# A change to a kernel

A Trainium2 kernel in Tile. Each change is traced through the code before it is run; then its result is given, and at the end why.

## The inputs

From the reference program:

~~~python
D_MODEL = 1024
BATCH = 1
SEQ = 1024
DEPTH = 1
D_RNN = D_MODEL
RNN_HEADS = 8
RNN_BLOCK = D_RNN // RNN_HEADS
RNN_CONV = 4
RG_C = 8.0
ATT_HEADS = 8
HEAD_DIM = 128
ATT_WIDTH = ATT_HEADS * HEAD_DIM
Q_BLOCK = 128
D_FF = 3 * D_MODEL
FFN_CONV = 3
EPS = 1e-6
IN_SPLITS = (D_RNN, D_RNN, ATT_WIDTH, ATT_WIDTH, ATT_WIDTH, D_MODEL, D_MODEL)
D_IN = sum(IN_SPLITS)
kernel_name = "hybrid_rglru_stickbreak_adaln_convffn"
_drawn_inputs = setup_inputs
def setup_inputs(seed: int = 0) -> dict:
    key = jax.random.key(seed)
    ks = jax.random.split(key, 24)
    n = jax.random.normal
    L, D = DEPTH, D_MODEL
    u = jax.random.uniform(ks[10], (L, D_RNN), minval=0.9, maxval=0.999)
    a0 = u ** (1.0 / RG_C)
    lam = jnp.log(a0) - jnp.log1p(-a0)
    return {
        "x": n(ks[0], (BATCH, SEQ, D), jnp.float32),
        "c": n(ks[1], (BATCH, D), jnp.float32),
        "ada_w": n(ks[2], (L, D, 6 * D), jnp.float32) * (0.5 * D ** -0.5),
        "ada_b": n(ks[3], (L, 6 * D), jnp.float32) * 0.01,
        "norm1_g": 1.0 + 0.05 * n(ks[4], (L, D), jnp.float32),
        "w_in": n(ks[5], (L, D, D_IN), jnp.float32) * D ** -0.5,
        "conv_w": n(ks[6], (L, RNN_CONV, D_RNN), jnp.float32) * RNN_CONV ** -0.5,
        "conv_b": n(ks[7], (L, D_RNN), jnp.float32) * 0.01,
        "rg_wa": n(ks[8], (L, RNN_HEADS, RNN_BLOCK, RNN_BLOCK), jnp.float32) * RNN_BLOCK ** -0.5,
        "rg_ba": n(ks[9], (L, D_RNN), jnp.float32) * 0.01,
        "rg_wx": n(ks[11], (L, RNN_HEADS, RNN_BLOCK, RNN_BLOCK), jnp.float32) * RNN_BLOCK ** -0.5,
        "rg_bx": n(ks[12], (L, D_RNN), jnp.float32) * 0.01,
        "rg_lambda": lam.astype(jnp.float32),
        "q_norm_g": 1.0 + 0.05 * n(ks[13], (L, HEAD_DIM), jnp.float32),
        "k_norm_g": 1.0 + 0.05 * n(ks[14], (L, HEAD_DIM), jnp.float32),
        "w_out": n(ks[15], (L, D, D), jnp.float32) * D ** -0.5,
        "norm2_g": 1.0 + 0.05 * n(ks[16], (L, D), jnp.float32),
        "ffn_up": n(ks[17], (L, D, 2 * D_FF), jnp.float32) * D ** -0.5,
        "ffn_conv_w": n(ks[18], (L, FFN_CONV, 2 * D_FF), jnp.float32) * FFN_CONV ** -0.5,
        "ffn_conv_b": n(ks[19], (L, 2 * D_FF), jnp.float32) * 0.01,
        "ffn_down": n(ks[20], (L, D_FF, D), jnp.float32) * D_FF ** -0.5,
    }
def setup_inputs(seed=0):
    import zlib
    import numpy as np
    out = dict(_drawn_inputs(seed))
    spreads = {}
    factors = {'ada_b': 2.856,
     'conv_b': 5.451,
     'rg_ba': 64.0,
     'rg_bx': 25.317,
     'q_norm_g': 8.0,
     'k_norm_g': 8.0,
     'ffn_conv_b': 8.0}
    for name, (base, spread) in spreads.items():
        noise = np.random.default_rng([zlib.crc32(name.encode()), seed]).standard_normal(out[name].shape)
        drawn = base * np.exp(spread * noise) if base else spread * noise
        out[name] = __import__('jax').numpy.asarray(drawn.astype(out[name].dtype))
    for name, factor in factors.items():
        out[name] = (out[name] * factor).astype(out[name].dtype)
    return out
~~~

## The kernel

This version passes the check below. Parts that the changes do not touch are left out, as marked.

~~~python
import math
from contextlib import ExitStack
import concourse.bass as bass
import concourse.tile as tile
from concourse import mybir
from concourse._compat import with_exitstack
from concourse.masks import make_identity
F32 = mybir.dt.float32
F32R = mybir.dt.float32r
I32 = mybir.dt.int32
BF16 = mybir.dt.bfloat16
AF = mybir.ActivationFunctionType
ALU = mybir.AluOpType
P = 128
S = 1024
D = 1024
NB = D // P
H2 = 512
HEADS = 8
DFF = 3072
NF = DFF // P
GRP = 6
EPS = 1e-6
RG_C = 8.0
COLS = [("g1", 8), ("cb", 8), ("ba", 8), ("bx", 8), ("lam", 8), ("g2", 8), ("gq", 1), ("gk", 1), ("cw", 32),
        ("ab", 48), ("fb", 48), ("fw", 144)]
RAWS = {"R": 3, "Q": 2, "a": 1, "d": 2}
AHEAD = 2000
@with_exitstack
def trunk(ctx, tc, x, x_t, c, cols, ada_t, w_in, rg_w, w_out, ffn_up, ffn_down, out):
# ... lines 31 to 34 left out
    tt = nc.vector.tensor_tensor
    stt = nc.vector.scalar_tensor_tensor
    tsc = nc.vector.tensor_scalar
    cst = ctx.enter_context(tc.tile_pool(name="cst", bufs=1))
    A = ctx.enter_context(tc.tile_pool(name="A", bufs=32))
    B = ctx.enter_context(tc.tile_pool(name="B", bufs=8))
    W = ctx.enter_context(tc.tile_pool(name="W", bufs=2))
    def atile(name):
        return A.tile([P, H2], F32R, tag="a", name=name)
    def btile(name):
        return B.tile([P, S], F32, tag="b", name=name)
    def lo_of(out_, full, hi_):
        return tt(out=out_, in0=full, in1=hi_.bitcast(F32), op=ALU.subtract)
    ident = cst.tile([P, P], F32, name="ident")
    make_identity(nc, ident)
    sel = W.tile([P, 4, P], F32, tag="raw", name="sel").rearrange("p k m -> p (k m)")[:, :256].rearrange("p (a b) -> p a b", a=16)
# ... lines 51 to 53 left out
    selr = cst.tile([P, 16, 16], F32R, name="selr")
    nc.vector.tensor_copy(selr, sel)
    par = cst.tile([P, sum(k for _, k in COLS)], F32, name="par")
    nc.sync.dma_start(par, cols)
    mod = cst.tile([P, 48], F32, name="mod")
# ... lines 59 to 62 left out
    def col(name, j=0, k=1):
        return par[:, first[name] + j:first[name] + j + k]
    one = ExitStack()
    pp = one.enter_context(tc.tile_pool(name="m1p", bufs=1, space=bass.MemoryType.PSUM))
    cb = one.enter_context(tc.tile_pool(name="cb", bufs=1)).tile([P, D], F32, name="cb")
    gqs = cst.tile([P, 1], F32, name="gqs")
    def rsqrt(pool, src, p, n, scale, name):
        size = P if p < P else n
        m, r, t = (pool.tile([P, size], F32, tag=f"rs_{k}", name=f"{name}{k}", bufs=1)[:p, :n] for k in "mrt")
        y = pool.tile([P, size], I32, tag="rs_y", name=name + "y", bufs=1)[:p, :n]
# ... lines 73 to 76 left out
        for _ in range(3):
# ... lines 78 to 82 left out
    s1 = cst.tile([P, NB], F32, name="s1")
    s2 = cst.tile([P, NB], F32, name="s2")
    sp8 = cst.tile([P, NB], F32, name="sp8")
    nsp8 = cst.tile([P, NB], F32, name="nsp8")
    def wsplit(w, j, n, name, ahead=AHEAD, lo_eng=None):
        kk = 4 // n
        parts = []
        with tc.high_priority(offset=ahead):
            for i in range(NB // kk):
                raw = W.tile([P, kk, n * P], F32, tag="raw", name=f"{name}r{i}", bufs=2)
                for b in range(n):
                    nc.sync.dma_start(raw[:, :, b * P:(b + 1) * P], w[j + b, :, kk * i:kk * i + kk, :])
                wh = W.tile([P, kk, n * P], F32R, tag="wh", name=f"{name}h{i}", bufs=4)
                wl = W.tile([P, kk, n * P], F32R, tag="wl", name=f"{name}l{i}", bufs=4)
# ... lines 97 to 100 left out
    def dot(t, n):
        stt(out=t, in0=t, scalar=1.0, in1=cb, op0=ALU.mult, op1=ALU.mult, accum_out=mod[:, n:n + 1])
    def modulate(t, n):
        dot(t, n)
        tt(out=mod[:, n:n + 1], in0=mod[:, n:n + 1], in1=col("ab", n), op=ALU.add)
    def halves(t, hf):
        return t[:, hf * H2:(hf + 1) * H2]
    def gemm(acc, parts, hi, lo, hfs, ks=range(NB)):
        for k in ks:
            wh, wl = parts[k // 4]
            for i, (w, r) in enumerate(((wh, hi), (wh, lo), (wl, hi))):
                for hf in hfs:
                    mm(acc[hf], w[:, k % 4], r[k][hf], start=(k == 0 and i == 0), stop=(k == NB - 1 and i == 2))
    def in_turn(F, tag, name, dt, n_w, n_f, count={}):
        n = count[tag] = count.get(tag, -1) + 1
        if n % (n_w + n_f) < n_w:
            return W.tile([P, H2], dt, tag=tag, name=name, bufs=n_w)
        return F.tile([P, H2], dt, tag=tag, name=name, bufs=n_f)
    def split(full, h_, l_):
        nc.scalar.copy(h_, full)
        lo_of(l_, full, h_)
    def blk(t):
        return t.rearrange("p (k m) -> p k m", k=4)
    class Seven:
        def __init__(self, nf, early, piece, kept, bank, rest_bank, steps):
            self.nf, self.n_early, self.piece, self.kept = nf, early, piece, kept
            self.bank, self.rest_bank, self.steps = bank, rest_bank, steps
            self.ups, self.ys, self.raw, self.banks_of, self.begun, self.begun_early = {}, {}, {}, {}, {}, {}
            self.Bm = {n: ([None] * 4, [None] * 4) for n in range(1, 8)}
            self.F, self.es_bufs, self.count, self.stay = None, 3, {}, ()
        def part_tiles(self, f, n):
            if n == 5:
                return [self.F.tile([P, H2], F32R, tag=f"x1{a}", name=f"u{a}{f}_5", bufs=2) for a in "hl"]
            return [in_turn(self.F, f"w{a}", f"u{a}{f}_{n}", F32R, 4, 1, self.count) for a in "hl"]
        def parts_of(self, f, n, key, tiles=None):
            h_, l_ = tiles or self.part_tiles(f, n)
            split(self.raw[f, key], h_, l_)
            self.ups[f, n] = h_, l_
        def raw_tile(self, key, name):
            if key == "W":
                return W.tile([P, H2], F32, tag="raw", name=name, bufs=2)
            return self.F.tile([P, H2], F32, tag=f"raw{key}", name=name, bufs=RAWS[key])
        def early_load(self, f, n, key):
            self.raw[f, n] = self.raw_tile(key, f"e{n}_{f}")
            nc.sync.dma_start(blk(self.raw[f, n]), self.piece(f, 0, n - 1))
        def load(self, f, key, row, half):
            self.raw[f, key] = self.raw_tile(key, f"{key}{f}")
            nc.sync.dma_start(blk(self.raw[f, key]), self.piece(f, row, half))
        def add(self, f, key, row, half):
            nc.gpsimd.dma_start(blk(self.raw[f, key]), self.piece(f, row, half), accum_op=ALU.add)
        def x1(self, f):
            self.parts_of(f, 5, "R")
            self.add(f, "R", 0, 0)
        def x2(self, f):
            self.parts_of(f, 6, "R")
            self.add(f, "R", 0, 1)
        def x3(self, f):
            self.parts_of(f, 7, "Q")
        def x4(self, f):
            self.parts_of(f, 3, "R")
        def a11(self, f):
            self.parts_of(f, 1, "Q")
            self.add(f, "Q", 1, 0)
        def a12(self, f):
            self.parts_of(f, 2, "a")
        def a22(self, f):
            self.parts_of(f, 4, "d")
        def load_r(self, f):
            self.load(f, "R", 1, 0)
            self.add(f, "R", 1, 1)
        def load_q(self, f):
            self.load(f, "Q", 0, 0)
            if f < self.n_early:
                self.add(f, "Q", 1, 0)
        def load_a(self, f):
            if f >= self.n_early:
                self.load(f, "a", 0, 1)
        def load_d(self, f):
            self.load(f, "d", 1, 1)
        def load_yg(self, f):
            if f < self.n_early:
                self.begun_early[f] = btile(f"yg{f}")
                nc.sync.dma_start(self.begun_early[f], self.kept[f])
        def product(self, bank, f, n, first, last, ks=range(4)):
            w = self.ups[f, n] if ks[-1] < 3 else self.ups.pop((f, n))
            for k in ks:
                cols_ = slice(k * P, (k + 1) * P)
                for i, (a, b) in enumerate(((0, 0), (0, 1), (1, 0))):
                    mm(bank, w[a][:, cols_], self.Bm[n][b][k], start=(first and k == 0 and i == 0),
                       stop=(last and k == 3 and i == 2), skip_group_check=True)
        def plus_parts(self, dst, src, n, i, op):
            for part in self.Bm[n]:
                tt(out=dst, in0=src, in1=part[i].bitcast(F32), op=op)
                src = dst
        def keep(self, n, i, full, tile_):
            self.Bm[n][0][i], self.Bm[n][1][i] = tile_(f"b{n}h{i}"), tile_(f"b{n}l{i}")
            split(full, self.Bm[n][0][i], self.Bm[n][1][i])
        def begin(self, f):
            if f >= self.nf:
                return
            bx = self.bank(f"bx{f}")
            if f < self.n_early:
                yg = self.begun_early.pop(f)
                self.product(bx, f, 6, True, False)
                if f in self.stay:
                    yv = btile(f"yv{f}")
                else:
                    yv = self.F.tile([P, S], F32, tag="es", name=f"yv{f}", bufs=self.es_bufs)
                tt(out=halves(yv, 0), in0=bx, in1=halves(yg, 1), op=ALU.add)
            else:
                yg, yv = btile(f"yg{f}"), None
                self.product(bx, f, 1, True, False)
                nc.scalar.copy(halves(yg, 1), bx)
            self.begun[f] = bx, yg, yv
        def up(self, f, extra={}):
            early_n = self.n_early
            is_early = f < early_n
# ... lines 218 to 230 left out
            else:
# ... lines 232 to 241 left out
                todo[4] = todo[4] + [(self.load_d, f + 1)]
            def total(dst, bank):
                if is_early:
                    tt(out=dst, in0=bank, in1=p1, op=ALU.add)
                else:
                    nc.scalar.copy(dst, bank)
# ... lines 248 to 281 left out
    ab1 = cst.tile([P, NB], F32, name="ab1")
    nc.vector.tensor_scalar_add(ab1, col("ab", 8, 8), 1.0)
    ada_rows = ada_t.rearrange("(n p) k -> n p k", p=P)
    def load_modulation(j):
        sc, sh = (F1.tile([P, D], F32, tag="es", name=f"ada{n}", bufs=4) for n in (8 + j, j))
        nc.sync.dma_start(sc, ada_rows[8 + j])
        nc.sync.dma_start(sh, ada_rows[j])
        return sc, sh
    def scale_shift(j, sc, sh):
        dot(sc, 8 + j)
        dot(sh, j)
        stt(out=s1[:, j:j + 1], in0=mod[:, 8 + j:9 + j], scalar=ab1[:, j:j + 1], in1=col("g1", j),
            op0=ALU.add, op1=ALU.mult)
        tt(out=mod[:, j:j + 1], in0=mod[:, j:j + 1], in1=col("ab", j), op=ALU.add)
    dram = ctx.enter_context(tc.tile_pool(name="dr", bufs=1, space=bass.MemoryType.DRAM))
    ybd = dram.tile([HEADS, P, S], F32, name="ybd")
    gbd = dram.tile([HEADS, P, S], F32, name="gbd")
    gad = dram.tile([HEADS, P, S], F32, name="gad")
    gts = dram.tile([2, D], F32, name="gts")
    rkd = dram.tile([HEADS, S], F32, name="rkd")
    x2d = dram.tile([NB, P, D], F32, name="x2d")
    b12d = dram.tile([4, P, H2], F32, name="b12d")
    yed = dram.tile([NF, P, S], F32, name="yed")
    td = dram.tile([NF, P, S], F32, name="td")
    ss = cst.tile([P, NB], F32, name="ss")
    begin_ = ExitStack()
    H1 = begin_.enter_context(tc.tile_pool(name="H1", bufs=24))
    F1 = begin_.enter_context(tc.tile_pool(name="F1", bufs=1))
    def h1tile(name, dt=F32R):
        return H1.tile([P, H2], dt, tag="h", name=name)
    def etile(name, dt=F32):
        return F1.tile([P, H2], dt, tag="e", name=name, bufs=3)
    def first_bank(name, count=[-1]):
        count[0] += 1
        return pp.tile([P, H2], F32, tag=("acc", "z", "tp")[count[0] % 3], name=name, bufs=2)
    def transposed(name, hf, j, count=[-1]):
        count[0] += 1
        px = pp.tile([P, H2], F32, tag=("st", "py")[count[0] % 2], name=name, bufs=1)
        for u in range(4):
            nc.tensor.transpose(px[:, u * P:(u + 1) * P], xr[4 * hf + u][:, j * P:(j + 1) * P], ident)
        return px
    def gate_steps(f):
        def finish(row):
            comp, h = PAIRS[f][row]
            y = gates.ys[f][row]
            if f in gates.stay:
                first_kq[comp, h] = y
                return
            act(y, y, AF.Sigmoid)
            nc.sync.dma_start((gbd if comp == 6 else gad)[h], y)
        return [[lambda: finish(0)], [lambda: finish(1)], [], [], []]
    PAIRS = ([((6, h), (6, h + 1)) for h in range(0, HEADS, 2)] + [((5, h), (5, h + 1)) for h in range(4, HEADS, 2)]
             + [((3, h), (2, h)) for h in range(2)])
    NP = len(PAIRS)
    first_kq = {}
    def pair_piece(f, row, half):
        comp, h = PAIRS[f][row]
        return w_in[comp * NB + h, :, 4 * half:4 * half + 4, :]
    gates = Seven(NP, NP, pair_piece, yed, first_bank, None, gate_steps)
    gates.stay = (NP - 2, NP - 1)
    gates.F, gates.es_bufs = F1, 4
    first_w = []
    turns1 = ([(f, 1) for f in range(5)] + [(f, 2) for f in range(5)]
              + [(5, 1), (6, 1), (5, 2), (7, 1), (6, 2), (7, 2)])
    raw_of = "WWRRRQQddWWdWdWd"
    with tc.manual_schedule():
        xr = [btile(f"xr{t}") for t in range(NB)]
        for k in range(4):
            for part, a in ((0, "h"), (1, "l")):
                gates.Bm[7][part][k] = atile(f"b7{a}{k}")
        ada, hn, hn1, loaded = {}, {}, {}, [0]
        def weights(n):
            for _ in range(n):
                gates.early_load(*turns1[loaded[0]], raw_of[loaded[0]])
                loaded[0] += 1
        def parts(q):
            f, n = turns1[q]
            gates.parts_of(f, n, n, (h1tile(f"uh{f}_1"), h1tile(f"ul{f}_1")) if n == 1 and f < 6 else None)
        def load_x(t):
            nc.sync.dma_start(xr[t], x[t * P:(t + 1) * P, :])
        def load_mod(j):
            if j < NB:
                ada[j] = load_modulation(j)
        def squares(t):
            junk = F1.tile([P, D], BF16, tag="x1h", name=f"junk1_{t}", bufs=2)
            act(junk, xr[t], AF.Square, accum_out=ss[:, t:t + 1])
        def norm(hf):
            ts = range(4 * hf, 4 * hf + 4)
            r = rsqrt(F1, ss[:, 4 * hf:4 * hf + 4], P, 4, 1.0 / D, f"r1_{hf}")
            for i, t in enumerate(ts):
                if i % 2:
                    act(xr[t], xr[t], AF.Identity, scale=r[:, i:i + 1])
                else:
                    tsc(out=xr[t], in0=xr[t], scalar1=r[:, i:i + 1], scalar2=None, op0=ALU.mult)
        def modulated(px, j, *dsts):
            for dst in dsts:
                act(dst, px, AF.Identity, bias=mod[:, j:j + 1], scale=s1[:, j:j + 1])
        def channels(j):
            px = transposed(f"px{j}_0", 0, j)
            n, i = (1, j) if j < 4 else (2, j - 4)
            for part, a in ((0, "h"), (1, "l")):
                gates.Bm[n][part][i] = atile(f"b{n}{a}{i}")
            hn[j] = etile(f"hn{j}")
            modulated(px, j, gates.Bm[n][0][i], hn[j])
            lo_of(gates.Bm[n][1][i], hn.pop(j), gates.Bm[n][0][i])
        def early(f, n, ks=range(4)):
            if n == 1 and ks[0] == 0:
                gates.banks_of[f] = first_bank(f"e{f}")
            bank = gates.banks_of[f]
            gates.product(bank, f, n, n == 1, n == 2, ks)
            if ks[-1] == 3:
                es = etile(f"es{f}_{n}")
                nc.scalar.copy(es, bank)
                nc.sync.dma_start(halves(yed[f], 2 - n), es)
        def second_half(i):
            modulated(transposed(f"px{i}_1", 1, i), i, b12[i])
            nc.sync.dma_start(b12d[i], b12[i])
            modulated(transposed(f"px{4 + i}_1", 1, 4 + i), 4 + i, b22[i])
            t3[i] = etile(f"t3_{i}")
            tt(out=t3[i], in0=b12[i], in1=b22[i], op=ALU.subtract)
            gates.plus_parts(t2s[i], t3[i], 1, i, ALU.subtract)
            stt(out=b12[i], in0=t2s[i], scalar=-1.0, in1=b22[i], op0=ALU.mult, op1=ALU.subtract)
            split(t3[i], gates.Bm[7][0][i], gates.Bm[7][1][i])
        def t4(i):
            t4s[i] = t2s[i] if i < 3 else etile("t4_3")
            gates.plus_parts(t4s[i], t2s[i], 2, i, ALU.add)
        def keep(n, i):
            src, tile_ = {6: (t2s, h1tile), 5: (b12, h1tile), 3: (b22, atile), 4: (t4s, h1tile)}[n]
            gates.keep(n, i, src[i], tile_)
        after = [[(0, 1, (0,)), (1, 1, (0,))],
                 [(0, 1, (1,)), (1, 1, (1,)), (2, 1, (0, 1)), (3, 1, (0, 1))],
                 [(0, 1, (2,)), (1, 1, (2,)), (2, 1, (2,)), (3, 1, (2,)), (4, 1, (0, 1, 2))],
                 [(f, 1, (3,)) for f in range(5)],
                 [(0, 2, (0,)), (1, 2, (0,)), (2, 2, (0,))],
                 [(0, 2, (1,)), (1, 2, (1,)), (2, 2, (1,)), (3, 2, (0, 1)), (4, 2, (0, 1))],
                 [(f, 2, (2,)) for f in range(5)], [(f, 2, (3,)) for f in range(5)]]
        splits = [(2, 3), (4,), (5, 6), (7,), (8, 9), (10,), (), (11, 12)]
        fetch = {0: [lambda: load_mod(2), lambda: weights(3)], 1: [lambda: load_mod(3), lambda: weights(2)],
                 2: [lambda: load_mod(4), lambda: weights(1)], 3: [lambda: load_mod(5), lambda: load_x(4), lambda: weights(2)],
                 4: [lambda: load_mod(6), lambda: load_x(5), lambda: load_x(6)],
                 5: [lambda: load_mod(7), lambda: load_x(7), lambda: gates.load_r(0)],
                 6: [lambda: weights(1), lambda: gates.load_q(0)], 7: [lambda: weights(2), lambda: gates.load_r(1)]}
        nc.sync.dma_start(cb, c.broadcast_to((P, D)))
        load_mod(0)
        for t in range(4):
            load_x(t)
        weights(2)
        load_mod(1)
        weights(2)
        scale_shift(0, *ada.pop(0))
        for t in range(4):
            squares(t)
        norm(0)
        parts(0)
        channels(0)
        parts(1)
        scale_shift(1, *ada.pop(1))
        channels(1)
        for j in range(NB):
            for do in fetch[j]:
                do()
            for q in splits[j]:
                parts(q)
            for f, n, ks in after[j]:
                early(f, n, ks)
            if j + 2 < NB:
                scale_shift(j + 2, *ada.pop(j + 2))
                channels(j + 2)
            if j == 5:
                for t in range(4, NB):
                    squares(t)
            if j == 6:
                norm(1)
        b22, b12, t2s = ([h1tile(f"n{n}_{i}", F32) for i in range(4)] for n in (22, 12, 2))
        t3, t4s = [None] * 4, [None] * 4
        plan = {0: [lambda: weights(1), lambda: gates.x1(0), lambda: gates.load_d(0)], 1: [lambda: gates.load_q(1), lambda: gates.load_yg(0)],
                2: [lambda: gates.x3(0)], 3: [lambda: gates.load_r(2)],
                4: [lambda: gates.x2(0)] + [lambda i=i: keep(6, i) for i in range(4)] + [lambda: gates.x1(1)],
                5: [lambda: gates.load_yg(1), lambda: keep(5, 0), lambda: keep(5, 1)]}
        for s_ in range(6):
            early(*turns1[10 + s_])
            if s_ < 4:
                second_half(s_)
            if 13 + s_ < len(turns1):
                parts(13 + s_)
            for do in plan[s_]:
                do()
        gates.begin(0)
        for i in range(4):
            keep(3, i)
        gates.up(0, {1: [lambda: keep(5, 2), lambda: keep(5, 3), lambda: t4(0)],
                     2: [lambda: t4(1), lambda: t4(2), lambda: keep(4, 0)], 3: [lambda: t4(3), lambda: keep(4, 1), lambda: keep(4, 2), lambda: keep(4, 3)]})
        for f in range(1, NP - 1):
            gates.up(f)
        b12r, v_raw = [None] * 4, []
        def load_b12(i):
            b12r[i] = gates.raw_tile("RRQQ"[i], f"b12r{i}")
            nc.sync.dma_start(b12r[i], b12d[i])
        def keep_b12(i):
            gates.Bm[7][0][i], gates.Bm[7][1][i] = atile(f"b12h{i}"), atile(f"b12l{i}")
            split(b12r[i], gates.Bm[7][0][i], gates.Bm[7][1][i])
        def first_load(i):
            v_raw.append(W.tile([P, 2, 2 * P], F32, tag="raw", name=f"wv0r{i}", bufs=2))
            for b in range(2):
                nc.sync.dma_start(v_raw[-1][:, :, b * P:(b + 1) * P], w_in[4 * NB + b, :, 2 * i:2 * i + 2, :])
        def first_part(i):
            first_w.append(tuple(W.tile([P, 2, 2 * P], F32R, tag=f"w{a}", name=f"wv0{a}{i}", bufs=4) for a in "hl"))
            split(v_raw[i], *first_w[i])
        gates.up(NP - 1, {1: [lambda: first_load(0), lambda: load_b12(0), lambda: load_b12(1), lambda: first_load(1)],
                          2: [lambda: load_b12(2), lambda: load_b12(3), lambda: keep_b12(0), lambda: first_part(0), lambda: first_load(2)],
                          4: [lambda: first_part(1), lambda: first_load(3), lambda: keep_b12(1), lambda: keep_b12(2)],
                          5: [lambda: keep_b12(3), lambda: first_part(2), lambda: first_part(3)]})
        for do in sum(gate_steps(NP - 1), []):
            do()
    hi = [[gates.Bm[1][0][k], gates.Bm[7][0][k]] for k in range(4)] + [[gates.Bm[2][0][k], gates.Bm[3][0][k]] for k in range(4)]
    lo = [[gates.Bm[1][1][k], gates.Bm[7][1][k]] for k in range(4)] + [[gates.Bm[2][1][k], gates.Bm[3][1][k]] for k in range(4)]
    begin_.close()
    m1 = one.enter_context(tc.tile_pool(name="m1", bufs=1, reuse_waits="tile"))
    lam = col("lam", 0, 8)
    tu = cst.tile([P, NB], F32, name="tu")
    ts_ = cst.tile([P, NB], F32, name="ts_")
    tz = cst.tile([P, NB], F32, name="tz")
# ... lines 504 to 507 left out
    tt(out=ts_, in0=ts_, in1=tu, op=ALU.mult)
    tt(out=tz, in0=ts_, in1=ts_, op=ALU.mult)
    nc.vector.memset(tu, 1.0 / 17)
    for m in (15, 13, 11, 9, 7, 5, 3, 1):
        tt(out=tu, in0=tu, in1=tz, op=ALU.mult)
        nc.vector.tensor_scalar_add(tu, tu, 1.0 / m)
    tt(out=tu, in0=tu, in1=ts_, op=ALU.mult)
# ... lines 515 to 520 left out
    def proj(comp, h, evac):
        if (comp, h) in first_kq:
            with tc.high_priority(offset=AHEAD):
                for hf in range(2):
                    evac(hf, halves(first_kq[comp, h], hf))
            return
        parts = wsplit(w_in, comp * NB + h, 1, f"w{comp}_{h}")
        for hf in range(2):
            acc = pp.tile([P, H2], F32, tag="acc", name=f"acc{comp}_{h}_{hf}", bufs=2)
            gemm({hf: acc}, parts, hi, lo, (hf,))
            with tc.high_priority(offset=AHEAD):
                evac(hf, acc)
    def pre(name):
        return m1.tile([P, H2], F32, tag="pre", name=name, bufs=4)
    def prr(name):
        return m1.tile([P, H2], F32R, tag="prr", name=name, bufs=4)
    def squares(st, base, hf, acc, nm):
        sh, sq, sl_ = prr(f"sh{nm}"), pre(f"sq{nm}"), prr(f"sl{nm}")
        act(sh, acc, AF.Square)
        act(sq, acc, AF.Square)
        lo_of(sl_, sq, sh)
        for s_ in (sh, sl_):
            for t in range(4):
                row = base + 4 * hf + t
                mm(st, selr[:, row], s_[:, t * P:(t + 1) * P], start=(row == 0 and s_ is sh),
                   stop=(row == 15 and s_ is sl_))
    def qk(h):
        st = pp.tile([P, H2], F32, tag="st", name=f"st{h}", bufs=1)[:16, :P]
        kg = [None, None]
        def evac_k(hf, acc):
            kg[hf] = pre(f"kg{h}_{hf}")
            act(kg[hf], acc, AF.Identity, scale=col("gk"))
            squares(st, 0, hf, acc, f"k{h}_{hf}")
        qh = B.tile([P, S], F32R, tag="b", name=f"qh{h}")
        ql = B.tile([P, S], F32R, tag="b", name=f"ql{h}")
        def evac_q(hf, acc):
            act(halves(qh, hf), acc, AF.Identity, scale=gqs)
            stt(out=halves(ql, hf), in0=acc, scalar=gqs, in1=halves(qh, hf).bitcast(F32),
                op0=ALU.mult, op1=ALU.subtract)
            squares(st, 8, hf, acc, f"q{h}_{hf}")
        proj(3, h, evac_k)
        proj(2, h, evac_q)
        with tc.high_priority(offset=AHEAD):
            r16 = rsqrt(m1, st, 16, P, 1.0 / P, f"r{h}")
            ptr = pp.tile([P, H2], F32, tag="st", name=f"rt{h}", bufs=1)[:, :16]
            nc.tensor.transpose(ptr, r16, ident[:16, :16])
            rkq = m1.tile([P, 24], F32, tag="rkq", name=f"rkq{h}", bufs=2)
# ... lines 568 to 570 left out
            kh = B.tile([P, S], F32R, tag="b", name=f"kh{h}")
            kl = B.tile([P, S], F32R, tag="b", name=f"kl{h}")
            for hf in range(2):
                rb = m1.tile([P, H2], F32, tag="prr", name=f"rb{h}_{hf}", bufs=4)
# ... lines 575 to 579 left out
    def values(h):
        parts = wsplit(w_in, 4 * NB + h, 2, f"wv{h}") if h else first_w
        vh = m1.tile([P, NB, 2 * P], F32R, tag="vh", name=f"vh{h}")
        vl = m1.tile([P, NB, 2 * P], F32R, tag="vl", name=f"vl{h}")
        for tq in range(4):
            hf = tq // 2
            acc = pp.tile([P, H2], F32, tag="acc", name=f"accv{h}_{tq}", bufs=2)
# ... lines 587 to 600 left out
    def attention(h, y, qh, ql, kh, kl, rkq, vt):
        vh, vl = vt
        d0 = (h % 2) * P
        for g in range(NB // 2):
            nslab = (2 * g + 5) // 4
            ah = [m1.tile([P, 4, 2, P], F32R, tag="ah", name=f"ah{h}_{g}_{i}", bufs=2) for i in range(nslab)]
            al = [m1.tile([P, 4, 2, P], F32R, tag="al", name=f"al{h}_{g}_{i}", bufs=2) for i in range(nslab)]
            for e in range(2):
# ... lines 609 to 612 left out
                for i in range((qb + 4) // 4 - 1, -1, -1):
# ... lines 614 to 616 left out
                    z = pp.tile([P, H2], F32, tag="z", name=f"z{h}_{qb}_{i}", bufs=2)
# ... lines 618 to 620 left out
                    beta = m1.tile([P, H2], F32, tag="beta", name=f"beta{h}_{qb}_{i}", bufs=3)
                    st = m1.tile([P, H2 + 1], F32, tag="st", name=f"stk{h}_{qb}_{i}", bufs=3)
# ... lines 623 to 639 left out
                    tp = pp.tile([P, H2], F32, tag="tp", name=f"tp{h}_{qb}_{i}", bufs=2)
# ... lines 641 to 645 left out
            ada = m1.tile([P, D], F32, tag="ada", name=f"ada{h}_{g}")
# ... lines 647 to 649 left out
            py = pp.tile([P, H2], F32, tag="py", name=f"py{h}_{g}", bufs=1)
# ... lines 651 to 657 left out
    def gate_row(i):
        n = (16, 40)[i]
        ptr = pp.tile([P, H2], F32, tag="st", name=f"gt{i}p", bufs=1)[:NB, :P]
        nc.tensor.transpose(ptr, mod[:, n:n + 8], ident)
        row = m1.tile([P, P], F32, tag="rs_m", name=f"gt{i}r")[:NB]
        nc.vector.tensor_copy(row, ptr)
        nc.sync.dma_start(gts[i].rearrange("(t p) -> t p", p=P), row)
    def gate_a(h):
        def evac_g(hf, acc):
            g = m1.tile([P, H2], F32, tag="ga", name=f"ga{h}_{hf}", bufs=2)
            act(g, acc, AF.Sigmoid)
            nc.sync.dma_start(halves(gad[h], hf), g)
        proj(5, h, evac_g)
    for h in range(HEADS):
        y = m1.tile([P, S], F32, tag="y", name=f"yb{h}", bufs=2)
        sg = m1.tile([P, S], F32, tag="sg", name=f"sg{h}", bufs=2)
# ... lines 674 to 688 left out
    fps = banks.enter_context(tc.tile_pool(name="fps", bufs=2, space=bass.MemoryType.PSUM))
    def acc_tile(name):
        return fps.tile([P, S], F32, tag="acc", name=name, bufs=3)
    m3 = ctx.enter_context(tc.tile_pool(name="m3", bufs=2, side="right"))
    wo = [[None, None] for _ in range(NB)]
    with ExitStack() as both:
        wo1 = both.enter_context(tc.tile_pool(name="wo1", bufs=1))
        def wo_rows(k, tags=None):
            h_, l_ = [], []
            for hf in range(2):
                raw = W.tile([P, H2], F32, tag="raw", name=f"wor{k}_{hf}", bufs=2)
                nc.sync.dma_start(raw, w_out[k * P:(k + 1) * P, hf * H2:(hf + 1) * H2])
                for lst, nm in ((h_, "h"), (l_, "l")):
                    if tags:
                        tag, n = tags[len(h_) + len(l_)]
                        lst.append(m2.tile([P, H2], F32R, tag=tag, name=f"wo{nm}{k}_{hf}", bufs=n))
                    else:
                        lst.append(wo1.tile([P, H2], F32R, tag=f"wo{nm}{k}_{hf}", name=f"wo{nm}{k}_{hf}"))
# ... lines 707 to 709 left out
        m2 = both.enter_context(tc.tile_pool(name="m2", bufs=2))
        def proj2(comp, h):
            parts = wsplit(w_in, comp * NB + h, 1, f"w{comp}_{h}")
            acc = acc_tile(f"acc{comp}_{h}")
            gemm([halves(acc, 0), halves(acc, 1)], parts, hi, lo, (0, 1))
            return acc
        def t2(tag, h, hf, dt=F32, bufs=2):
            return m2.tile([P, H2], dt, tag=tag, name=f"{tag}{h}_{hf}", bufs=bufs)
        order = [None]
        def act_next(*args, **kw):
            with tc.issue_after(order[0]) if order[0] is not None else ExitStack():
                order[0] = act(*args, **kw).ins
        def lru_head(h):
            acc = proj2(0, h)
            raw = m2.tile([P, 2, P], F32, tag="rg", name=f"rg{h}")
            nc.sync.dma_start(raw, rg_w[h])
            gh = m2.tile([P, 2, P], F32R, tag="rgh", name=f"rgh{h}")
            gl = m2.tile([P, 2, P], F32R, tag="rgl", name=f"rgl{h}")
# ... lines 728 to 741 left out
            for hf in range(2):
# ... lines 743 to 745 left out
                for i, (b, nm, lst) in enumerate((("ba", "r", rs), ("bx", "i", is_))):
                    pg = fps.tile([P, H2], F32, tag="px", name=f"pg{h}_{hf}_{b}", bufs=2)
# ... lines 748 to 777 left out
        def gate(comp, h, func):
            acc = proj2(comp, h)
            gs = []
            for hf in range(2):
                gs.append(t2(f"gate{comp}", h, hf))
                with tc.high_priority(offset=AHEAD):
                    act_next(gs[hf], halves(acc, hf), func)
            return gs
        gt1 = wo1.tile([P, D], F32, name="gt1", bufs=1)
# ... lines 787 to 815 left out
        x2 = []
        def out_block(t):
# ... lines 818 to 827 left out
            for nf in range(2):
                og = m2.tile([P, H2], F32, tag="hs", name=f"og{t}_{nf}")
# ... lines 830 to 833 left out
            junk = m2.tile([P, D], BF16, tag="hs", name=f"junk2_{t}")
            ss = m3.tile([P, 1], F32, tag="ss", name=f"ss2_{t}")
# ... lines 836 to 838 left out
        def bank_tile(name):
            return halves(acc_tile(name), 0)
        def normed(hf, j, dsts):
            px = fps.tile([P, H2], F32, tag="px", name=f"px2{hf}_{j}", bufs=2)
            for u in range(4):
                nc.tensor.transpose(px[:, u * P:(u + 1) * P], x2[4 * hf + u][:, j * P:(j + 1) * P], ident)
            for dst in dsts:
                act(dst, px, AF.Identity, bias=mod[:, 24 + j:25 + j], scale=s2[:, j:j + 1])
        def conv_steps(f):
            def taps(i, d):
                j, y = ((f, fu.ys[f][0]), (NF + f, fu.ys[f][1]))[i]
                if d == 0:
                    cs[f, i] = btile(f"c{j}")
                    act(cs[f, i], y, AF.Identity, bias=col("fb", j), scale=col("fw", 2 * 48 + j))
                else:
                    stt(out=cs[f, i][:, d:], in0=y[:, :S - d], scalar=col("fw", (2 - d) * 48 + j), in1=cs[f, i][:, d:],
                        op0=ALU.mult, op1=ALU.add)
            def gate():
                act(cs[f, 0], cs[f, 0], AF.Gelu_apprx_tanh)
            def finish():
                tt(out=cs[f, 0], in0=cs[f, 0], in1=cs[f, 1], op=ALU.mult)
                nc.sync.dma_start(td[f], cs[f, 0])
            return [[lambda: taps(0, 0), lambda: taps(0, 1)], [lambda: taps(0, 2), lambda: taps(1, 0)],
                    [lambda: taps(1, 1)], [gate, lambda: taps(1, 2)], [finish]]
        EARLY = 6
        cs = {}
        fu = Seven(NF, EARLY, lambda f, row, half: ffn_up[f + NF * row, :, 4 * half:4 * half + 4, :], yed, bank_tile,
                   lambda name: fps.tile([P, H2], F32, tag="px", name=name, bufs=2), conv_steps)
        Bm = fu.Bm
        for t in range(4):
            out_block(t)
        for n, j0 in ((1, 0), (2, 4)):
            for i in range(4):
                h_, l_ = atile(f"b{n}h{i}"), atile(f"b{n}l{i}")
                hn = m3.tile([P, H2], F32, tag="hn", name=f"hn0_{j0 + i}", bufs=3)
# ... lines 874 to 882 left out
    H = ctx.enter_context(tc.tile_pool(name="H", bufs=24, reuse_waits="tile"))
    F = ctx.enter_context(tc.tile_pool(name="F", bufs=1, reuse_waits="tile"))
    def htile(name, dt=F32R):
        return H.tile([P, H2], dt, tag="h", name=name)
    fu.F = F
    def early(f, n):
        if n == 1:
            fu.banks_of[f] = bank_tile(f"e{f}"), F.tile([P, S], F32, tag="es", name=f"es{f}", bufs=3)
        bank, es = fu.banks_of[f]
        fu.product(bank, f, n, n == 1, n == 2)
        nc.scalar.copy(halves(es, 2 - n), bank)
        if n == 2:
            nc.sync.dma_start(yed[f], es)
    b12, b22, t2s = ([htile(f"n{n}_{i}", F32) for i in range(4)] for n in (12, 22, 2))
    t4s = [F.tile([P, H2], F32, tag="raw", name=f"t4_{i}", bufs=4) for i in range(4)]
    keep = fu.keep
# ... lines 899 to 904 left out
    t3 = [None] * 4
    def second_half(i):
        normed(1, i, (b12[i],))
        normed(1, 4 + i, (b22[i],))
        t3[i] = m3.tile([P, H2], F32, tag="hn", name=f"t3_{i}", bufs=3)
        tt(out=t3[i], in0=b12[i], in1=b22[i], op=ALU.subtract)
        fu.plus_parts(t2s[i], t3[i], 1, i, ALU.subtract)
        stt(out=b12[i], in0=t2s[i], scalar=-1.0, in1=b22[i], op0=ALU.mult, op1=ALU.subtract)
    def t4(i):
        fu.plus_parts(t4s[i], t2s[i], 2, i, ALU.add)
    def early_part(q):
        if q < 2 * EARLY:
            f, n = turns[q]
            fu.parts_of(f, n, n)
            if q == 6:
                fu.early_load(*turns[11], "a")
    plan = {2: [lambda: fu.load_r(1)], 3: [lambda: keep(7, 0, t3[0], htile), lambda: fu.load_q(0)],
            4: [lambda: fu.x1(0), lambda: keep(7, 1, t3[1], htile), lambda: fu.load_yg(0)],
            5: [lambda: keep(7, 2, t3[2], htile), lambda: fu.load_q(1)],
            6: [lambda: keep(7, 3, t3[3], htile), lambda: keep(6, 0, t2s[0], atile), lambda: keep(6, 1, t2s[1], atile)],
            7: [lambda: keep(6, 2, t2s[2], atile), lambda: keep(6, 3, t2s[3], atile), lambda: fu.x1(1), lambda: keep(5, 0, b12[0], atile)],
            8: [lambda: fu.load_r(2), lambda: fu.x2(0), lambda: keep(5, 1, b12[1], atile)],
# ... lines 927 to 932 left out
    with tc.manual_schedule():
        for s_ in range(2 * EARLY + 1):
# ... lines 935 to 946 left out
        gt2 = F.tile([P, D], F32, tag="es", name="gt2", bufs=3)
        nc.sync.dma_start(gt2, gts[1:2].broadcast_to((P, D)))
        def down_load(f, part):
            t = in_turn(F, "raw", f"dn{f}_{part}", F32, 2, 4)
            hf = part % 2
            if part < 2:
                nc.sync.dma_start(t, td[f][:, hf * H2:(hf + 1) * H2])
            else:
                nc.sync.dma_start(t, ffn_down[f * P:(f + 1) * P, hf * H2:(hf + 1) * H2])
                if f >= NF - GRP:
                    nc.gpsimd.tensor_tensor(out=t, in0=t, in1=halves(gt2, hf), op=ALU.mult)
            draws[f, part] = t
        def down_part(f, part):
            place = f % 7
            tile_ = htile if place in (1, 5, 6) else atile
            dparts[f, part] = tile_(f"d{part}h{f}"), tile_(f"d{part}l{f}")
            split(draws.pop((f, part)), *dparts[f, part])
        todo = [(f, part) for f in range(NF) for part in (0, 2, 3, 1)]
        at = [0, 0]
        def prepare(n, upto):
            for _ in range(n):
                if at[1] == len(todo) or todo[at[1]][0] >= upto:
                    return
                while at[0] < min(at[1] + 6, len(todo)):
                    down_load(*todo[at[0]])
                    at[0] += 1
                down_part(*todo[at[1]])
                at[1] += 1
# ... lines 975 to 977 left out
        fps = ctx.enter_context(tc.tile_pool(name="dps", bufs=4, space=bass.MemoryType.PSUM, reuse_waits="tile"))
        last_conv = conv_steps(NF - 1)
        sums = {}
        def block_of(acc, t, f, nfs, first, last):
            hf, ts_ = t // 4, slice((t % 4) * P, (t % 4 + 1) * P)
            for i, (a, w) in enumerate(((0, 0), (0, 1), (1, 0))):
                for nf in nfs:
                    mm(halves(acc, nf), dparts[f, hf][a][:, ts_], dparts[f, 2 + nf][w], start=(first and i == 0),
                       stop=(last and i == 2))
        for g0 in range(0, NF, GRP):
            final = g0 + GRP == NF
            for hf in range(2):
                ts_of = range(4 * hf, 4 * hf + 4)
                accs = {t: fps.tile([P, S], F32, tag="d", name=f"ad{t}_{g0}", bufs=4) for t in ts_of}
                def close(t, cs_, acc):
                    if g0 == 0:
                        sums[t] = btile(f"sum{t}")
                        nc.scalar.copy(sums[t], acc)
                        return
                    tt(out=sums[t][:, cs_], in0=acc[:, cs_], in1=sums[t][:, cs_], op=ALU.add)
                    if final:
                        nc.sync.dma_start(out[t * P:(t + 1) * P, cs_], sums[t][:, cs_])
# ... lines 1000 to 1004 left out
                else:
                    for i in range(GRP):
# ... lines 1007 to 1014 left out
                        elif g0 + 2 * GRP == NF and hf and i == GRP - 1:
                            for t in range(NB):
                                xt = F.tile([P, S], F32, tag="es", name=f"x3_{t}", bufs=3)
# ... lines 1018 to 1026 left out
    def blocks(w):
        return w.reshape(NB, P, -1, P).transpose(2, 1, 0, 3)
# ... lines 1029 to 1045 left out
def kernel(**inputs):
# ... lines 1047 to 1050 left out
    for name, a in lay_out(inputs).items():
        arrays[f"in_{name}_dram"] = a
        args.append(nc.dram_tensor(f"in_{name}_dram", a.shape, mybir.dt.from_np(a.dtype), kind="ExternalInput").ap())
    args.append(nc.dram_tensor("out_0_dram", (1, S, D), F32, kind="ExternalOutput").ap())
# ... lines 1055 to 1059 left out
~~~

## The check

Each version is built for the chip and then run in the instruction-level simulator with its race detector on. The run must end, and the outputs must be finite and agree with the reference within bounds. A version can fail by a data race, a semaphore race, a deadlock, NaN or inf, wrong values, a read of memory that it has not written, or a refusal by the build. The simulator fills memory that was never written with NaN and refuses most reads of bytes that still belong to an earlier tile. Tile gives a tile its slot at its first write; tiles of one tag take their slots in the order in which the code first writes them, while other ready work may be reordered; a deadlock over slots is found when the kernel is built.

## Change 1, to the kernel above

~~~diff
--- before.py
+++ after.py
@@ -341,22 +341,25 @@
     gates.stay = (NP - 2, NP - 1)
     gates.F, gates.es_bufs = F1, 4
     first_w = []
-    turns1 = ([(f, 1) for f in range(5)] + [(f, 2) for f in range(5)]
-              + [(5, 1), (6, 1), (5, 2), (7, 1), (6, 2), (7, 2)])
+    turns1 = ([(f, 1) for f in range(5)] + [(f, 2) for f in range(4)]
+              + [(5, 1), (4, 2), (6, 1), (5, 2), (7, 1), (6, 2), (7, 2)])
     raw_of = "WWRRRQQddWWdWdWd"
     with tc.manual_schedule():
         xr = [btile(f"xr{t}") for t in range(NB)]
         for k in range(4):
             for part, a in ((0, "h"), (1, "l")):
                 gates.Bm[7][part][k] = atile(f"b7{a}{k}")
-        ada, hn, hn1, loaded = {}, {}, {}, [0]
+        first_parts = [[h1tile(f"u{a}{f}_1") for a in "hl"] for f in range(4)]
+        b22, t2s, b12, t4s = ([h1tile(f"n{n}_{i}", F32) for i in range(4)] for n in (22, 2, 12, 4))
+        t3 = [None] * 4
+        ada, loaded = {}, [0]
         def weights(n):
             for _ in range(n):
                 gates.early_load(*turns1[loaded[0]], raw_of[loaded[0]])
                 loaded[0] += 1
         def parts(q):
             f, n = turns1[q]
-            gates.parts_of(f, n, n, (h1tile(f"uh{f}_1"), h1tile(f"ul{f}_1")) if n == 1 and f < 6 else None)
+            gates.parts_of(f, n, n, first_parts[f] if n == 1 and f < 4 else None)
         def load_x(t):
             nc.sync.dma_start(xr[t], x[t * P:(t + 1) * P, :])
         def load_mod(j):
@@ -377,13 +380,13 @@
             for dst in dsts:
                 act(dst, px, AF.Identity, bias=mod[:, j:j + 1], scale=s1[:, j:j + 1])
         def channels(j):
-            px = transposed(f"px{j}_0", 0, j)
             n, i = (1, j) if j < 4 else (2, j - 4)
             for part, a in ((0, "h"), (1, "l")):
                 gates.Bm[n][part][i] = atile(f"b{n}{a}{i}")
-            hn[j] = etile(f"hn{j}")
-            modulated(px, j, gates.Bm[n][0][i], hn[j])
-            lo_of(gates.Bm[n][1][i], hn.pop(j), gates.Bm[n][0][i])
+            modulated(transposed(f"px{j}_0", 0, j), j, gates.Bm[n][0][i], (t2s, t4s)[n - 1][i])
+        def rest(j):
+            n, i = (1, j) if j < 4 else (2, j - 4)
+            lo_of(gates.Bm[n][1][i], (t2s, t4s)[n - 1][i], gates.Bm[n][0][i])
         def early(f, n, ks=range(4)):
             if n == 1 and ks[0] == 0:
                 gates.banks_of[f] = first_bank(f"e{f}")
@@ -399,28 +402,30 @@
             modulated(transposed(f"px{4 + i}_1", 1, 4 + i), 4 + i, b22[i])
             t3[i] = etile(f"t3_{i}")
             tt(out=t3[i], in0=b12[i], in1=b22[i], op=ALU.subtract)
-            gates.plus_parts(t2s[i], t3[i], 1, i, ALU.subtract)
+            tt(out=t2s[i], in0=t3[i], in1=t2s[i], op=ALU.subtract)
             stt(out=b12[i], in0=t2s[i], scalar=-1.0, in1=b22[i], op0=ALU.mult, op1=ALU.subtract)
             split(t3[i], gates.Bm[7][0][i], gates.Bm[7][1][i])
+            keep(3, i)
         def t4(i):
-            t4s[i] = t2s[i] if i < 3 else etile("t4_3")
-            gates.plus_parts(t4s[i], t2s[i], 2, i, ALU.add)
+            dst = t4s[i] if i < 3 else etile("t4_3")
+            tt(out=dst, in0=t2s[i], in1=t4s[i], op=ALU.add)
+            t4s[i] = dst
         def keep(n, i):
             src, tile_ = {6: (t2s, h1tile), 5: (b12, h1tile), 3: (b22, atile), 4: (t4s, h1tile)}[n]
             gates.keep(n, i, src[i], tile_)
         after = [[(0, 1, (0,)), (1, 1, (0,))],
                  [(0, 1, (1,)), (1, 1, (1,)), (2, 1, (0, 1)), (3, 1, (0, 1))],
-                 [(0, 1, (2,)), (1, 1, (2,)), (2, 1, (2,)), (3, 1, (2,)), (4, 1, (0, 1, 2))],
-                 [(f, 1, (3,)) for f in range(5)],
-                 [(0, 2, (0,)), (1, 2, (0,)), (2, 2, (0,))],
-                 [(0, 2, (1,)), (1, 2, (1,)), (2, 2, (1,)), (3, 2, (0, 1)), (4, 2, (0, 1))],
-                 [(f, 2, (2,)) for f in range(5)], [(f, 2, (3,)) for f in range(5)]]
-        splits = [(2, 3), (4,), (5, 6), (7,), (8, 9), (10,), (), (11, 12)]
-        fetch = {0: [lambda: load_mod(2), lambda: weights(3)], 1: [lambda: load_mod(3), lambda: weights(2)],
-                 2: [lambda: load_mod(4), lambda: weights(1)], 3: [lambda: load_mod(5), lambda: load_x(4), lambda: weights(2)],
-                 4: [lambda: load_mod(6), lambda: load_x(5), lambda: load_x(6)],
-                 5: [lambda: load_mod(7), lambda: load_x(7), lambda: gates.load_r(0)],
-                 6: [lambda: weights(1), lambda: gates.load_q(0)], 7: [lambda: weights(2), lambda: gates.load_r(1)]}
+                 [(f, 1, (2,)) for f in range(4)], [(f, 1, (3,)) for f in range(4)],
+                 [(0, 2, (0,)), (1, 2, (0,)), (4, 1, range(4)), (2, 2, (0,))],
+                 [(0, 2, (1,)), (1, 2, (1,)), (2, 2, (1,)), (3, 2, (0, 1))],
+                 [(f, 2, (2,)) for f in range(4)] + [(5, 1, range(4))], [(f, 2, (3,)) for f in range(4)]]
+        splits = [(2, 3), (), (4, 5), (6, 7), (8,), (9,), (), ()]
+        fetch = [[lambda: load_mod(3), lambda: weights(2)], [lambda: load_mod(4), lambda: load_x(4), lambda: weights(2)],
+                 [lambda: load_mod(5), lambda: load_x(5), lambda: load_x(6)],
+                 [lambda: load_mod(6), lambda: load_x(7), lambda: weights(2)],
+                 [lambda: load_mod(7), lambda: weights(1), lambda: gates.load_r(0)],
+                 [lambda: weights(1), lambda: gates.load_q(0)], [lambda: gates.load_r(1), lambda: weights(1)],
+                 [lambda: weights(2), lambda: gates.load_q(1)]]
         nc.sync.dma_start(cb, c.broadcast_to((P, D)))
         load_mod(0)
         for t in range(4):
@@ -428,49 +433,51 @@
         weights(2)
         load_mod(1)
         weights(2)
+        load_mod(2)
         scale_shift(0, *ada.pop(0))
         for t in range(4):
             squares(t)
         norm(0)
+        channels(0)
         parts(0)
-        channels(0)
+        rest(0)
         parts(1)
         scale_shift(1, *ada.pop(1))
         channels(1)
         for j in range(NB):
             for do in fetch[j]:
                 do()
+            if j + 2 < NB:
+                scale_shift(j + 2, *ada.pop(j + 2))
+                channels(j + 2)
+            if j + 1 < NB:
+                rest(j + 1)
             for q in splits[j]:
                 parts(q)
             for f, n, ks in after[j]:
                 early(f, n, ks)
-            if j + 2 < NB:
-                scale_shift(j + 2, *ada.pop(j + 2))
-                channels(j + 2)
-            if j == 5:
+            if j == 3:
                 for t in range(4, NB):
                     squares(t)
-            if j == 6:
+            if j == 4:
                 norm(1)
-        b22, b12, t2s = ([h1tile(f"n{n}_{i}", F32) for i in range(4)] for n in (22, 12, 2))
-        t3, t4s = [None] * 4, [None] * 4
-        plan = {0: [lambda: weights(1), lambda: gates.x1(0), lambda: gates.load_d(0)], 1: [lambda: gates.load_q(1), lambda: gates.load_yg(0)],
-                2: [lambda: gates.x3(0)], 3: [lambda: gates.load_r(2)],
-                4: [lambda: gates.x2(0)] + [lambda i=i: keep(6, i) for i in range(4)] + [lambda: gates.x1(1)],
-                5: [lambda: gates.load_yg(1), lambda: keep(5, 0), lambda: keep(5, 1)]}
+        plan = {0: [lambda: weights(1), lambda: gates.x1(0), lambda: gates.load_yg(0)], 1: [lambda: gates.load_d(0), lambda: gates.x1(1)],
+                2: [lambda: gates.x3(0), lambda: gates.load_yg(1)], 3: [lambda: gates.load_r(2), lambda: gates.x2(0)],
+                4: [lambda i=i: keep(6, i) for i in range(4)],
+                5: [lambda: t4(0), lambda: t4(1), lambda: t4(2), lambda: t4(3), lambda: keep(5, 0), lambda: keep(5, 1)]}
+        parts(10)
+        parts(11)
         for s_ in range(6):
             early(*turns1[10 + s_])
             if s_ < 4:
                 second_half(s_)
-            if 13 + s_ < len(turns1):
-                parts(13 + s_)
+                parts(12 + s_)
             for do in plan[s_]:
                 do()
         gates.begin(0)
-        for i in range(4):
-            keep(3, i)
-        gates.up(0, {1: [lambda: keep(5, 2), lambda: keep(5, 3), lambda: t4(0)],
-                     2: [lambda: t4(1), lambda: t4(2), lambda: keep(4, 0)], 3: [lambda: t4(3), lambda: keep(4, 1), lambda: keep(4, 2), lambda: keep(4, 3)]})
+        keep(5, 2)
+        keep(5, 3)
+        gates.up(0, {1: [lambda: keep(4, 0)], 2: [lambda: keep(4, 1), lambda: keep(4, 2)], 3: [lambda: keep(4, 3)]})
         for f in range(1, NP - 1):
             gates.up(f)
         b12r, v_raw = [None] * 4, []
~~~

### Trace

1. Diff, hunk by hunk.
- `turns1`: (4,2) moves from index 9 to index 10, (5,1) from 10 to 9. Still 16 entries, matching the 16 letters of `raw_of`.
- `first_parts`, `b22`, `t2s`, `b12`, `t4s`: named early, tag "h" of H1 (24 slots).
- `parts`: only f < 4 takes h tiles, so (4,1) and (5,1) move to the `wh`/`wl` ring.
- `channels`/`rest`: the fp32 copy goes to `t2s`/`t4s` instead of an `e` tile, and the subtraction is issued later.
- `second_half`, `t4`: read the fp32 copy instead of adding the two parts; `keep(3, i)` moves in.
- `after`, `splits`, `fetch`: new timetable; it touches raw tags, ring tags, PSUM banks and the sync queue.
- Loop body: scale_shift/channels/rest before parts and early; squares at j 3, norm at j 4.
- `plan` and tail: parts(10) and parts(11) after the loop, keeps moved.

2. Are the h slots enough? Initially 8 + 16 = 24, exactly the pool. `keep(6)` needs 8: the `first_parts` are last read by `early(f, 1, (3,))` at j = 3. `keep(5)` needs 8: `b22` gives 4 after its keep(3), `t2s` gives 4 after keep(6) and t4. `keep(4, 0)` needs 2: `b12` gives 4 after keep(5), and `t4s[3]` gives 1 because t4(3) writes `etile("t4_3")`. Each later keep(4) also releases a `t4s` tile. The counts suffice.

3. Who writes the moved operands? `channels(j)` sends the affine result to both `gates.Bm[n][0][i]` and `(t2s, t4s)[n - 1][i]`, for all j from 0 to 7, before any `second_half` or `t4`. `tt(out=t2s[i], in0=t3[i], in1=t2s[i], op=ALU.subtract)` is t3 minus the first channel half, the same value as before apart from rounding. In-place elementwise fp32 with two SBUF inputs is an ordinary VectorE operation. That question closes on the `modulated(...)` line.

4. A tiles: b7, b1 and b2 take 24, b3 takes 8: 32 in all, the pool's `bufs=32`. No excess.

5. PSUM banks: `first_bank` turns over three tags with two slots each, six banks. e0 to e3 open at j = 0 and 1, e4 at j = 4, e5 at j = 6. e6 comes with `turns1[11]`, after e0's last copy at j = 7. Each bank sees one `start` and n = 2 continues into it. No bank is shared by two open groups.

6. Ring `wh`/`wl`: q4 to q7 take the W slots, q8 the F slot, q9 the slot of q4. q4 is (4,1), last read by `(4, 1, range(4))` at j = 4, before parts(9) at j = 5. q10 can take the slot of q9, which is (5,1), last read at j = 6, before parts(10). Closed by that `after` entry.

7. Raw loads. Four come before the loop (indices 0 to 3); then j0: 4, 5; j1: 6, 7; j3: 8, 9; j4: 10; j5: 11; j6: 12; j7: 13, 14; plan 0: 15. Letters W sit at 0, 1, 9, 10, 12, 14, and the tag "raw" has `bufs=2`. Load 9 needs parts(0), 10 needs parts(1), 12 needs parts(9) from j = 5. Load 14, in `fetch[7]`, finds both slots held by 10 and 12. parts(10) is no longer at j = 5: it stands after the loop. So load 14 waits for parts(10).

8. Is a load written ahead of its releasing split an error in itself? The earlier version loaded index 11 (d) in `fetch[3]` ahead of parts(7) in `splits[3]`, and it passes. There the wait crosses engines and the split depends on nothing behind that load. So the question is whether parts(10) depends on anything queued behind load 14 on sync.

9. Work at j = 7, in code order. Sync first gets `gates.load_r`-free `fetch[7]`: load 13, load 14, load_q(1). Then `after[7]` is `[(f, 2, (3,)) for f in range(4)]`. Each one runs `es = etile(...)`, `nc.scalar.copy(es, bank)`, `nc.sync.dma_start(halves(yed[f], 2 - n), es)`. These four stores sit behind load 14 on sync, in code order.

10. `etile` has `bufs=3`. Copies for f = 0, 1, 2 take all three slots even if every earlier `es` has left. The copy for f = 3 needs the slot of es0_2, released only by its store on sync. ScalarE is a strict FIFO by the Trainium skill's PSUM page, and the first half of parts(10), `nc.scalar.copy(h_, full)` in `split`, is written after that copy.

11. The ring of waits: load 14 waits for the readers of raw 10, that is parts(10). parts(10)'s ScalarE copy stands behind es3_2's copy. That copy waits for es0_2's store. The store stands behind load 14 on sync. Can another slot break it? The other raw slot holds index 12, split at s_ = 0, later still. All `e` slots belong to es0_2, es1_2, es2_2, whose stores are all behind load 14. Could the order be changed? The block is inside `tc.manual_schedule()`, which appears to keep the written order on each engine. If the scheduler were free to send the ready stores ahead of the blocked load, the ring would open; the printed lines do not show such freedom.

12. Did the earlier version have this ring? There parts(10) was in `splits[5]`, ahead of the j = 7 stores, so load 14 had its slot. The changed `splits`, with (9,) at j = 5 and nothing at j = 6 and 7, creates it.

13. Remaining loads. Modulation pairs: `load_mod(2)` waits for `scale_shift(0)`, whose data is queued earlier; each later one waits for the scale_shift two behind. Load 13 (d) needs parts(7) or parts(8), done by j = 4. R and Q reloads need splits from j = 0 to 3. No second ring is visible. The middle of `up` is left out and is not judged.

14. Weighing: values, slots by count, banks and first writes hold. The one fault is the ring through load 14, the three `e` slots and ScalarE's order. With the written order kept it is met on every run, before any output exists, and slot cycles are found at build. The forecast is a deadlock; the remaining doubt is whether the scheduler may reorder sync.

Verdict before the run: it deadlocks (chance of passing: 12 in 100).

### Result

The version deadlocked.

~~~text
DeadlockException: Deadlock detected!
Tile e2_6_566 (needed by I-567, InstDMACopy from kernel.py::145) is waiting for a slot of tag 'raw' of pool 'W' (bufs=2); all of that tag's slots are held by e2_4_424, e2_5_533.
Tile es3_2_592 (needed by I-593, InstTensorCopy from kernel.py::397) is waiting for a slot of tag 'e' of pool 'F1' (bufs=3); all of that tag's slots are held by es0_2_574, es1_2_580, es2_2_586.
If the tiles on a line above must be live at the same time, raise bufs= for their tag or give some of them another tag.
  line 1062, in kernel: with tile.TileContext(nc, schedule_with_timeline_sim=True) as tc:
~~~

## Trying a fix

Step 11's ring is the message: `e2_6` is load 14, blocked by `e2_4` (10) and `e2_5` (12); `es3_2` waits on `es0_2`, `es1_2`, `es2_2`, whose stores stand behind it. Load 14 must follow `parts(10)`.

~~~diff
--- before.py
+++ after.py
@@ -426,5 +426,5 @@
                  [lambda: load_mod(7), lambda: weights(1), lambda: gates.load_r(0)],
                  [lambda: weights(1), lambda: gates.load_q(0)], [lambda: gates.load_r(1), lambda: weights(1)],
-                 [lambda: weights(2), lambda: gates.load_q(1)]]
+                 [lambda: weights(1), lambda: gates.load_q(1)]]
         nc.sync.dma_start(cb, c.broadcast_to((P, D)))
         load_mod(0)
@@ -467,4 +467,5 @@
                 5: [lambda: t4(0), lambda: t4(1), lambda: t4(2), lambda: t4(3), lambda: keep(5, 0), lambda: keep(5, 1)]}
         parts(10)
+        weights(1)
         parts(11)
         for s_ in range(6):
~~~

The four j = 7 stores now precede load 14 on sync, so `es3_2` gets its slot and `parts(10)` can free `e2_4`. Load 14 still precedes `parts(14)` at s_ = 2, and load 15 follows `parts(11)`, its d slot's release. The h and A counts are unchanged. The main risk is a later ring hidden so far: `q15` now sits between `x3(0)` and `x2(0)` in the part ring, and `up` is partly left out. A pass is likelier than not. Chance of passing: 74 in 100.

The patched version passed the check.

The run confirms that load 14 behind `parts(10)` opens the ring, and that `up`, partly left out, builds with the new part order the forecast feared; the patched version was not run on a chip. The patch cures the fault. Load 14 loses its place ahead of `load_q(1)` and the four stores, where it could not start before `parts(10)` anyway. The two edits are one move, tested together. The try's "Load 14 must follow `parts(10)`" is too strict: by the rule in step 8, load 14 need only stand behind the store of `es0_2`, which frees the slot that the copy to `es3_2` waits for. That order was not run.

## Why change 1 failed

A tile's slot is free only after the last use of the tile that held it, so in a manually ordered kernel a load written before that use holds back everything behind it on its queue until that use is done. By the rule in step 8, this is safe only while the releasing split waits on nothing behind the load. In the kernel above, `parts(10)` stood in `splits[5]`, ahead of load 14 itself. Moved after the loop, its ScalarE copy stands behind the copy to `es3_2`, which waits for a store behind load 14.

On a chip. The build stops while the instructions are being ordered, so no program exists and nothing reaches a chip.

The trace in hindsight. The forecast was right, and by the real cause. Steps 7 and 9 to 11 decided it, and they hold. Step 11 partly guessed that `manual_schedule()` "appears to keep the written order"; the result bears that out, since the stores did not overtake the blocked load. Step 13 left the middle of `up` unjudged; the patched version, which moves only load 14, builds through it and passes.

To carry over. When the last use of a tile moves later in a manually ordered kernel, or a load that reuses its slot moves earlier, recheck that load: if it is written first, see whether that last use waits, through any chain of engines and slots, on anything queued behind the load. Here the chain ran through ScalarE and the three `e` slots to a store.
